# A change to a kernel

A Trainium2 kernel in Tile for eight cores. Each change is traced through the code before it is run; then its result is given, and at the end why.

## The inputs

From the reference program:

~~~python
D_MODEL = 2048
BATCH = 1
SEQ = 256
DEPTH = 1
CHUNK = 64
EPS = 1e-5
HEAD_DIM = 64
N_HEADS = 32
N_KV = 8
GQ = N_HEADS // N_KV
WINDOW = 128
WIN_CHUNKS = WINDOW // CHUNK
Q_DIM = N_HEADS * HEAD_DIM
KV_DIM = N_KV * HEAD_DIM
SSD_EXPAND = 2
D_INNER = SSD_EXPAND * D_MODEL
SSD_HEAD_DIM = 64
SSD_HEADS = D_INNER // SSD_HEAD_DIM
SSD_GROUPS = 8
D_STATE = 128
CONV_K = 4
CONV_DIM = D_INNER + 2 * SSD_GROUPS * D_STATE
SSD_CHUNK = CHUNK
D_FF = 4 * D_MODEL
N_BRANCH = 2
SPLIT_SIZES = (Q_DIM, KV_DIM, KV_DIM, D_INNER, CONV_DIM, SSD_HEADS, N_BRANCH * D_MODEL)
SPLIT_IDX = tuple(int(i) for i in np.cumsum(SPLIT_SIZES)[:-1])
D_IN_PROJ = int(sum(SPLIT_SIZES))
kernel_name = "hybrid_swa_sink_alibi_ssd_gated_merge"
_drawn_inputs = setup_float32
def setup_float32(seed: int = 0) -> dict:
    key = jax.random.key(0)
    ks = jax.random.split(key, 20)
    f32 = jnp.float32
    nrm = lambda k, shape, s: jax.random.normal(k, shape, f32) * s
    dt0 = jnp.exp(jax.random.uniform(ks[8], (SSD_HEADS,), f32) * (math.log(0.1) - math.log(0.001)) + math.log(0.001))
    return {
        "x": nrm(ks[0], (BATCH, SEQ, D_MODEL), 1.0),
        "norm1_w": 1.0 + nrm(ks[1], (D_MODEL,), 0.02),
        "w_in": nrm(ks[2], (D_MODEL, D_IN_PROJ), D_MODEL ** -0.5),
        "gate_bias": nrm(ks[3], (N_BRANCH * D_MODEL,), 0.02),
        "attn_sinks": nrm(ks[4], (N_HEADS,), 1.0),
        "w_o_attn": nrm(ks[5], (Q_DIM, D_MODEL), Q_DIM ** -0.5),
        "conv_w": nrm(ks[6], (CONV_K, CONV_DIM), CONV_K ** -0.5),
        "conv_b": nrm(ks[7], (CONV_DIM,), 0.02),
        "dt_bias": dt0 + jnp.log(-jnp.expm1(-dt0)),
        "a_log": jnp.log(jax.random.uniform(ks[9], (SSD_HEADS,), f32, 1.0, 16.0)),
        "d_skip": 1.0 + nrm(ks[10], (SSD_HEADS,), 0.02),
        "ssd_norm_w": 1.0 + nrm(ks[11], (D_INNER,), 0.02),
        "w_o_ssd": nrm(ks[12], (D_INNER, D_MODEL), D_INNER ** -0.5),
        "w_out": nrm(ks[13], (D_MODEL, D_MODEL), D_MODEL ** -0.5),
        "norm2_w": 1.0 + nrm(ks[14], (D_MODEL,), 0.02),
        "w_up": nrm(ks[15], (D_MODEL, D_FF), D_MODEL ** -0.5),
        "w_down": nrm(ks[16], (D_FF, D_MODEL), D_FF ** -0.5),
        "norm_final_w": 1.0 + nrm(ks[17], (D_MODEL,), 0.02),
    }
def setup_float32(seed=0):
    import zlib
    import numpy as np
    out = dict(_drawn_inputs(seed))
    spreads = {}
    factors = {'norm1_w': 3.313,
     'gate_bias': 8.0,
     'attn_sinks': 29.536,
     'conv_b': 3.928,
     'd_skip': 200.0,
     'ssd_norm_w': 16.241,
     'norm2_w': 10.053,
     'norm_final_w': 22.412}
    for name, (base, spread) in spreads.items():
        noise = np.random.default_rng([zlib.crc32(name.encode()), seed]).standard_normal(out[name].shape)
        drawn = base * np.exp(spread * noise) if base else spread * noise
        out[name] = __import__('jax').numpy.asarray(drawn.astype(out[name].dtype))
    for name, factor in factors.items():
        out[name] = (out[name] * factor).astype(out[name].dtype)
    return out
def setup_inputs():
    return {k: jnp.asarray(v).astype(jnp.bfloat16) for k, v in setup_float32(0).items()}
~~~

## The kernel

This version passes the check below. Parts that the changes do not touch are left out, as marked.

~~~python
import numpy as np
import ml_dtypes
from concourse import mybir, bass
BF = mybir.dt.bfloat16
F32 = mybir.dt.float32
A = mybir.AluOpType
AF = mybir.ActivationFunctionType
AX = mybir.AxisListType
ET = mybir.EngineType
G8 = [list(range(8))]
EPS = 1e-5
OQ, OK_, OV, OZ, OXS, OB, OC, ODT, OGA, OGS = (
    0, 2048, 2560, 3072, 7168, 11264, 12288, 13312, 13376, 15424)
def input_shard_spec():
    C = ("core_a", "core_b", "hbm")
    return {
        "attn_sinks": (C,), "dt_bias": (C,), "a_log": (C,), "d_skip": (C,),
        "ssd_norm_w": (C,), "norm2_w": (C,),
        "w_o_attn": (None, C), "w_o_ssd": (None, C), "w_out": (None, C),
        "w_up": (None, C), "w_down": (C, None),
    }
def _consts():
    bf = ml_dtypes.bfloat16
    j = np.arange(128)
    ident = np.eye(128)
    u1 = (j[:, None] > j[None, :]).astype(np.float64)
    tri = (j[:, None] <= j[None, :]).astype(np.float64)
    blk = (j[:, None] // 8 == j[None, :] // 8).astype(np.float64)
    c2 = np.concatenate([u1, tri], 1).astype(bf)
    BIG = 1e30
    da = np.full((128, 128), BIG)
    db = np.zeros((128, 128))
    for q in range(128):
        qi = q % 64
        if q < 64:
            da[q, :64] = np.abs(qi - np.arange(64))
        else:
            da[q] = np.abs(64 + qi - j)
        db[q] = np.abs(64 + qi - j)
    dist = np.concatenate([da, db], 1).astype(bf)
    slopes = (2.0 ** (-8.0 * np.arange(1, 33, dtype=np.float64) / 32)).astype(np.float32)
    return ident.astype(bf), c2, blk.astype(bf), dist, (-slopes).reshape(8, 4)
def kernel(tc, ins, outs):
    from contextlib import ExitStack
    with ExitStack() as es:
        _body(tc, ins, outs, es)
def _body(tc, ins, outs, es):
    nc = tc.nc
    out = outs[0]
    ident_np, c2_np, blk_np, dist_np, nslopes = _consts()
    ident_d = nc.inline_tensor(ident_np, name="ident_d")
    c2_d = nc.inline_tensor(c2_np, name="c2_d")
    blk_d = nc.inline_tensor(blk_np, name="blk_d")
    dist_d = nc.inline_tensor(dist_np, name="dist_d")
    slope_d = nc.inline_tensor(nslopes, name="slope_d")
    x_in = ins["x"]
    w_in = ins["w_in"]
    pid_s = nc.sync.partition_id()
    pid_t = nc.tensor.partition_id()
    pid_g = nc.gpsimd.partition_id()
    es.enter_context(tc.manual_schedule())
    wp = es.enter_context(tc.sbuf_pool(name="wp", bufs=1))
    cp = es.enter_context(tc.sbuf_pool(name="cp", bufs=1))
    wk = es.enter_context(tc.sbuf_pool(name="wk", bufs=2))
    wk1 = es.enter_context(tc.sbuf_pool(name="wk1", bufs=1))
    pm = es.enter_context(tc.psum_pool(name="pm", bufs=4))
    pa = es.enter_context(tc.psum_pool(name="pa", bufs=4))
    def mm_ps(name):
        return pm.tile([128, 512], F32, name=name, tag="mm")
    def ax_ps(name, shape=(128, 512), dt=F32):
        return pa.tile(list(shape), dt, name=name, tag="ax")
    def w1k(shape, dt, name):
        return wk.tile(shape, dt, name=name, tag="w1k", bufs=7)
    def w2k(shape, dt, name):
        return wk.tile(shape, dt, name=name, tag="w2k", bufs=7)
    V_, S_, G_, T_ = nc.vector, nc.scalar, nc.gpsimd, nc.tensor
    hsl = [slice(0, 128), slice(128, 256)]
    DEPTH = 3
    hold = None
    stream = []
    def wdma(dst, src):
        nonlocal hold
        i = nc.sync.dma_start(out=dst, in_=src)
        if len(stream) >= DEPTH:
            tc.add_manual_dep(i.ins, stream[-DEPTH].ins.name,
                              mybir.DependencyInfo(mybir.DependencyClass.Sync, mybir.DependencyReason.DATA),
                              reason="weight stream depth")
        if hold is not None:
            tc.add_manual_dep(i.ins, hold.ins.name,
                              mybir.DependencyInfo(mybir.DependencyClass.Sync, mybir.DependencyReason.DATA),
                              reason="weights behind exchange")
        stream.append(i)
    def wload(dst, src, nk, step):
        for k in range(0, nk, step):
            wdma(dst[:, k:k + step, :], src[k * 128:(k + step) * 128, :].rearrange("(k p) c -> p k c", p=128))
    def wcols(dst, off, n, step=16):
        for k in range(0, 16, step):
            wdma(dst[:, k:k + step, :],
                 w_in[k * 128:(k + step) * 128, bass.ds(pid_s * n + off, n)].rearrange("(k p) c -> p k c", p=128))
    ident = cp.tile([128, 128], BF, name="ident")
    S_.dma_start(out=ident[:], in_=ident_d[:, :])
    n1r = cp.tile([16, 128], BF, name="n1r")
    S_.dma_start(out=n1r[:], in_=ins["norm1_w"][:].rearrange("(j c) -> j c", c=128))
    x_t = wk1.tile([128, 2, 2048], BF, name="x_t", tag="t8b")
    for h in range(2):
        for c in range(2):
            cs = slice(c * 1024, (c + 1) * 1024)
            (nc.sync, S_)[c].dma_start(out=x_t[:, h, cs], in_=x_in[0, h * 128:(h + 1) * 128, cs])
    warm = cp.tile([128, 512], BF, name="warm")
    V_.memset(warm[:], 0.0)
    ps_w = ax_ps("ps_warm")
    def warm_pe(n):
        for i in range(n):
            T_.matmul(ps_w[:], warm[:, 0:128], warm[:], start=True, stop=True)
    warm_pe(8)
    eps0 = cp.tile([128, 2], F32, name="eps0")
    V_.memset(eps0[:], 1.0)
    S_.activation(eps0[:, 1:2], eps0[:, 0:1], AF.Square)
    dtb = cp.tile([128, 8], BF, name="dtb")
    S_.dma_start(out=dtb[:], in_=ins["dt_bias"][:].partition_broadcast(128))
    dsk = cp.tile([128, 8], BF, name="dsk")
    S_.dma_start(out=dsk[:], in_=ins["d_skip"][:].partition_broadcast(128))
    alog = cp.tile([128, 8], BF, name="alog")
    S_.dma_start(out=alog[:], in_=ins["a_log"][:].partition_broadcast(128))
    cw5 = cp.tile([5, 768], BF, name="cw5")
    cwd, cbd = ins["conv_w"], ins["conv_b"]
    for o, n, off in ((0, 512, 0), (512, 128, 4096), (640, 128, 5120)):
        G_.dma_start(out=cw5[0:4, o:o + n], in_=cwd[:, bass.ds(pid_g * n + off, n)])
        G_.dma_start(out=cw5[4:5, o:o + n], in_=cbd[bass.ds(pid_g * n + off, n)].rearrange("(t c) -> t c", t=1))
    nslope = cp.tile([128, 4], F32, name="nslope")
    G_.dma_start(out=nslope[:], in_=slope_d[bass.ds(pid_g, 1), :].rearrange("a b -> (a b)").partition_broadcast(128))
    w_dt = wp.tile([128, 16, 8], BF, name="w_dt")
    w_xs = wp.tile([128, 16, 512], BF, name="w_xs", tag="sA")
    w_bqk = wp.tile([128, 16, 640], BF, name="w_bqk", tag="sD")
    w_z = wp.tile([128, 16, 512], BF, name="w_z", tag="sB")
    w_g = wp.tile([128, 16, 512], BF, name="w_g", tag="sC")
    def xs_cols(c):
        for k, n in ((0, 2), (2, 2), (4, 4), (8, 8)) if c == 0 else ((0, 8), (8, 8)):
            wdma(w_xs[:, k:k + n, c * 256:(c + 1) * 256],
                 w_in[k * 128:(k + n) * 128, bass.ds(pid_s * 512 + (OXS + c * 256), 256)]
                 .rearrange("(k p) c -> p k c", p=128))
    xs_cols(0)
    wcols(w_dt[:], ODT, 8)
    dist = cp.tile([128, 2, 128], BF, name="dist")
    nc.sync.dma_start(out=dist[:], in_=dist_d[:, :].rearrange("p (h c) -> p h c", h=2))
    xs_cols(1)
    c2 = cp.tile([128, 2, 128], BF, name="c2")
    nc.sync.dma_start(out=c2[:], in_=c2_d[:, :].rearrange("p (a b) -> p a b", a=2))
    u1, tri = (c2[:, i, :] for i in range(2))
    wcols(w_bqk[:, :, 0:128], OB, 128, 8)
    wcols(w_bqk[:, :, 128:256], OC, 128, 8)
    sink = cp.tile([128, 4], BF, name="sink")
    nc.sync.dma_start(out=sink[:], in_=ins["attn_sinks"][:].partition_broadcast(128))
    wcols(w_bqk[:, :, 256:320], OK_, 64)
    wcols(w_bqk[:, :, 320:384], OV, 64)
    wcols(w_bqk[:, :, 384:640], OQ, 256, 8)
    wcols(w_z[:], OZ, 512, 4)
    wnr = cp.tile([4, 128], BF, name="wnr")
    nc.sync.dma_start(out=wnr[:], in_=ins["ssd_norm_w"][:].rearrange("(t c) -> t c", c=128))
    n2r = cp.tile([2, 128], BF, name="n2r")
    nc.sync.dma_start(out=n2r[:], in_=ins["norm2_w"][:].rearrange("(t c) -> t c", c=128))
    gbr = cp.tile([2, 256], BF, name="gbr")
    nc.sync.dma_start(out=gbr[:], in_=ins["gate_bias"][:].rearrange("(a c) -> a c", a=2)[:, bass.ds(pid_s * 256, 256)])
    wcols(w_g[:, :, 0:256], OGA, 256, 8)
    wcols(w_g[:, :, 256:512], OGS, 256, 8)
    w_os = wp.tile([128, 32, 256], BF, name="w_os", tag="sE")
    wload(w_os[:], ins["w_o_ssd"], 32, 8)
    w_oa = wp.tile([128, 16, 256], BF, name="w_oa")
    wload(w_oa[:], ins["w_o_attn"], 16, 8)
    w_out = wp.tile([128, 16, 256], BF, name="w_out")
    wload(w_out[:, 0:8, :], ins["w_out"][0:1024, :], 8, 8)
    ones_b = cp.tile([128, 128], BF, name="ones_b")
    G_.memset(ones_b[:], 1.0)
    mhalf = cp.tile([128, 2], F32, name="mhalf")
    G_.memset(mhalf[:], -0.5)
    kz = wk1.tile([128, 2, 256], BF, name="kz")
    G_.memset(kz[:], 0.0)
    ss = cp.tile([128, 2], F32, name="ss")
    hT = wk1.tile([128, 16, 256], BF, name="hT", tag="t8a")
    xps = [pm.tile([128, 8, 128], BF, name=f"xps{h}", tag="mm") for h in range(2)]
    xpk = [pm.tile([128, 4, 256], BF, name=f"xpk{i}", tag="mm") for i in range(2)]
    def square(h):
        junk = wk1.tile([128, 2048], BF, name="junk", tag="t4")
        S_.activation(junk[:], x_t[:, h, :], AF.Square, accum_out=ss[:, h:h + 1])
    def x_tr(h, k):
        dst = xps[h][:, k, :] if k < 8 else xpk[k // 4 - 2][:, k % 4, hsl[h]]
        T_.transpose(dst, x_t[:, h, k * 128:(k + 1) * 128], ident[:])
    def hT_copy(h, i):
        V_.tensor_tensor(out=hT[:, i * 4:i * 4 + 4, hsl[h]], in0=xps[h][:, i * 4:i * 4 + 4, :],
                         in1=w1c[:, i * 4:i * 4 + 4].unsqueeze(2).to_broadcast([128, 4, 128]), op=A.mult)
    for k in range(8):
        x_tr(0, k)
    ps = ax_ps("ps_w1", (128, 16), BF)
    T_.transpose(ps[:], n1r[:], ident[0:16, 0:16])
    w1c = cp.tile([128, 16], F32, name="w1c")
    V_.tensor_copy(w1c[:], ps[:])
# ... lines 197 to 203 left out
    for h in range(2):
        for c in range(2):
            T_.transpose(ps_xo[:, c, hsl[h]], x_t[:, h, bass.ds(pid_t * 256 + c * 128, 128)], ident[:])
    warm_pe(1)
    for i in range(2):
        for h in range(2):
            hT_copy(h, i)
    for k in (8, 10):
        V_.tensor_tensor(out=hT[:, k:k + 2, :], in0=xpk[0][:, k - 8:k - 6, :],
                         in1=w1c[:, k:k + 2].unsqueeze(2).to_broadcast([128, 2, 256]), op=A.mult)
    for k in range(12, 16):
        S_.activation(hT[:, k, :], xpk[1][:, k - 12, :], AF.Copy, scale=w1c[:, k:k + 1])
    xT = wk1.tile([128, 2, 256], BF, name="xT")
    S_.copy(xT[:], ps_xo[:])
    var = cp.tile([128, 2], F32, name="var")
    G_.tensor_scalar(out=var[:], in0=ss[:], scalar1=1.0 / 2048, scalar2=EPS, op0=A.mult, op1=A.add)
    rstd = cp.tile([128, 2], F32, name="rstd")
    G_.tensor_tensor(out=rstd[:], in0=var[:], in1=mhalf[:], op=A.pow)
    rhi_b = cp.tile([128, 2], BF, name="rhi_b")
    V_.tensor_copy(rhi_b[:], rstd[:])
    rhl = cp.tile([128, 2, 2], F32, name="rhl")
    V_.tensor_copy(rhl[:, 0, :], rhi_b[:])
    V_.tensor_tensor(out=rhl[:, 1, :], in0=rstd[:], in1=rhl[:, 0, :], op=A.subtract)
    dg = wk1.tile([128, 2, 2, 128], BF, name="dg")
    for i in range(2):
        for h in range(2):
            V_.tensor_scalar(out=dg[:, i, h, :], in0=ident[:], scalar1=rhl[:, i, h:h + 1], scalar2=None, op0=A.mult)
    rstdh = cp.tile([128, 2], F32, name="rstdh")
    V_.tensor_scalar(out=rstdh[:], in0=rstd[:], scalar1=0.5, scalar2=None, op0=A.mult)
    rq = cp.tile([128, 2], F32, name="rq")
    V_.tensor_scalar(out=rq[:], in0=rstd[:], scalar1=0.125, scalar2=None, op0=A.mult)
    bias = wk1.tile([128, 2, 4, 128], F32, name="bias", tag="t4")
    for h in range(2):
        for gi in range(4):
            G_.tensor_scalar(out=bias[:, h, gi, :], in0=dist[:, h, :], scalar1=nslope[:, gi:gi + 1],
                             scalar2=None, op0=A.mult)
    xcT = wk1.tile([128, 6, 256], BF, name="xcT")
    rbc = cp.tile([128, 256], F32, name="rbc")
    def proj(name, w, cs):
        p = mm_ps(name)
        for k in range(16):
            T_.matmul(p[:, 0:256], w[:, k, cs], hT[:, k, :], start=(k == 0), stop=(k == 15))
        return p
    def proj2(name, w, c0, part, ps=mm_ps):
        if part == 0:
            proj2.p = [ps(name + "a"), ps(name + "b")]
        for k in range(part * 8, part * 8 + 8):
            for c in range(2):
                T_.matmul(proj2.p[c][:, 0:256], w[:, k, c0 + c * 128:c0 + c * 128 + 128], hT[:, k, :],
                          start=(k == 0), stop=(k == 15))
        return proj2.p
    cu_, acc_, th_ = {}, {}, {}
    def cu(t, p):
        u = w1k([128, 256], F32, "cu")
        V_.tensor_tensor(out=u[:], in0=p[:, 0:256], in1=rbc[:], op=A.mult)
        acc = w1k([128, 256], F32, "cacc")
        S_.activation(acc[:], u[:], AF.Identity, scale=par[:, t, 3:4], bias=par[:, t, 4:5])
        cu_[t], acc_[t] = u, acc
    def tap(t, k):
        s = 3 - k
        u, acc = cu_[t], acc_[t]
        V_.scalar_tensor_tensor(out=acc[:, s:], in0=u[:, :256 - s], scalar=par[:, t, k:k + 1],
                                in1=acc[:, s:], op0=A.mult, op1=A.add)
        if k == 2:
            th = w1k([128, 256], F32, "cth")
            S_.activation(th[:], acc[:], AF.Tanh)
            th_[t] = th
    def fin_c(t):
        V_.scalar_tensor_tensor(out=xcT[:, t, :], in0=th_[t][:], scalar=1.0, in1=acc_[t][:], op0=A.add, op1=A.mult)
    def cstep(t, p):
        tap(t, 0)
        cu(t + 1, p)
        tap(t, 1)
        fin_c(t - 1)
        tap(t, 2)
    def send(cc, dst, src, sem, pat, mode="repeat"):
        inc = cc.remote_dma_broadcast_einops(dst, src, remote_sem=sem, **{mode: pat})
        cc.wait_inc(sem, inc, acquire=[dst])
    evst = wp.tile([128, 16, 512], BF, name="evst", tag="sA")
    evs = [evst[:, 8 * h:8 * h + 8, :].rearrange("p r (c t) -> p r c t", c=4) for h in range(2)]
    evat = wk1.tile([128, 8, 512], BF, name="evat", tag="t8b")
    eva = evat[:].rearrange("p r (c t) -> p r c t", c=2)
    proj2("p_xa", w_xs, 0, 0, ax_ps)
    E = []
    def seg(h):
        e = w2k([128, 8, 128], BF, "E")
        for i in range(2):
            ps = ax_ps("ps_seg")
            T_.matmul(ps[:], u1, segr[h][:, i * 4:(i + 1) * 4, :].rearrange("p r l -> p (r l)"), start=True, stop=True)
            S_.activation(e[:, i * 4:(i + 1) * 4, :].rearrange("p r l -> p (r l)"), ps[:], AF.Exp)
        E.append(e)
    p0, p1 = proj2("p_xa", w_xs, 0, 1)
    ps = ax_ps("ps_rbc")
    for i in range(2):
        T_.matmul(ps[:, 0:256], ones_b[:], dg[:, i, :, :].rearrange("p h c -> p (h c)"), start=(i == 0), stop=(i == 1))
    V_.tensor_copy(rbc[:], ps[:, 0:256])
    ps = ax_ps("ps_par", (128, 6, 8), BF)
    for t in range(6):
        T_.transpose(ps[:, t, 0:5], cw5[:, t * 128:(t + 1) * 128], ident[0:5, 0:5])
    par = cp.tile([128, 6, 5], F32, name="par")
    V_.tensor_scalar(out=par[:], in0=ps[:, :, 0:5], scalar1=0.5, scalar2=None, op0=A.mult)
    expA = wk1.tile([128, 8], F32, name="expA")
    S_.activation(expA[:], alog[:], AF.Exp)
    ps_dt = mm_ps("ps_dt")
    for h in range(2):
        for k in range(16):
            T_.matmul(ps_dt[:, h * 8:h * 8 + 8], hT[:, k, hsl[h]], w_dt[:, k, :], start=(k == 0), stop=(k == 15))
    vdt = wk1.tile([128, 2, 8], F32, name="vdt")
    nab = wk1.tile([128, 2, 8], F32, name="nab")
    eab = wk1.tile([128, 2, 8], F32, name="eab")
    lab = wk1.tile([128, 2, 8], F32, name="lab")
    dt = wk1.tile([128, 2, 8], F32, name="dt")
    a_t = wk1.tile([128, 2, 8], F32, name="a_t")
    a_b = wk1.tile([128, 2, 8], BF, name="a_b")
    cu(0, p0)
    for h in range(2):
        V_.scalar_tensor_tensor(out=vdt[:, h, :], in0=ps_dt[:, h * 8:h * 8 + 8], scalar=rstd[:, h:h + 1],
                                in1=dtb[:], op0=A.mult, op1=A.add)
    cu(1, p1)
    V_.scalar_tensor_tensor(out=nab[:], in0=vdt[:], scalar=-1.0, in1=vdt[:], op0=A.mult, op1=A.min)
# ... lines 324 to 332 left out
    tap(1, 2)
    V_.scalar_tensor_tensor(out=dt[:], in0=vdt[:], scalar=0.0, in1=lab[:], op0=A.max, op1=A.add)
    cu(2, p2)
    V_.scalar_tensor_tensor(out=a_t[:], in0=dt[:], scalar=-1.0,
                            in1=expA[:].unsqueeze(1).to_broadcast([128, 2, 8]), op0=A.mult, op1=A.mult)
    fin_c(0)
    V_.tensor_copy(a_b[:], a_t[:])
    segr = []
    for h in range(2):
        sg = w2k([128, 8, 128], BF, "segr")
        G_.tensor_tensor(out=sg[:], in0=tri.unsqueeze(1).to_broadcast([128, 8, 128]),
                         in1=a_t[:, h, :].unsqueeze(2).to_broadcast([128, 8, 128]), op=A.mult)
        segr.append(sg)
    cu(3, p3)
    fin_c(1)
    pB = proj("p_B", w_bqk, slice(0, 128))
    for k in range(3):
        tap(2, k)
        tap(3, k)
    pC = proj("p_C", w_bqk, slice(128, 256))
    cu(4, pB)
    fin_c(2)
    fin_c(3)
    seg(0)
    seg(1)
    tap(4, 0)
    tap(4, 1)
    cu(5, pC)
    tap(4, 2)
    tap(5, 0)
    fin_c(4)
    tap(5, 1)
    tap(5, 2)
    fin_c(5)
    qT = wk1.tile([128, 2, 256], BF, name="qT")
    def q_tile(c, mid=None):
        p_q = mm_ps(f"p_q{c}")
        for k in range(16):
            T_.matmul(p_q[:, 0:256], w_bqk[:, k, 384 + c * 128:512 + c * 128], hT[:, k, :], start=(k == 0), stop=(k == 15))
            if k == 7 and mid is not None:
                r = mid()
        S_.copy(qT[:, c, :], p_q[:, 0:256])
        return r if mid is not None else None
    M, X, xD = [], [], []
    def ssd_pre(h):
        ps = ax_ps("ps_cb")
        T_.matmul(ps[:, 0:128], xcT[:, 4, hsl[h]], xcT[:, 5, hsl[h]], start=True, stop=True)
        CBm = wk.tile([128, 128], BF, name="CBm", tag="CBm")
        V_.tensor_tensor(out=CBm[:], in0=ps[:, 0:128], in1=tri, op=A.mult)
        ps = ax_ps("ps_tr", (128, 640), BF)
        n = 5 if h == 0 else 4
        for t in range(n):
            T_.transpose(ps[:, t * 128:(t + 1) * 128], xcT[:, t, hsl[h]], ident[:])
        x = w1k([128, 8, 64], BF, "X")
        V_.tensor_tensor(out=x[:], in0=ps[:, 0:512].rearrange("p (r d) -> p r d", r=8),
                         in1=dt[:, h, :].unsqueeze(2).to_broadcast([128, 8, 64]), op=A.mult)
        X.append(x)
        m = w2k([128, 8, 128], BF, "M")
        V_.tensor_tensor(out=m[:], in0=E[h][:], in1=CBm[:].unsqueeze(1).to_broadcast([128, 8, 128]), op=A.mult)
        M.append(m)
        if h == 0:
            bt = wk1.tile([128, 128], BF, name="Bt")
            S_.copy(bt[:], ps[:, 512:640])
            xd = wk1.tile([128, 8, 64], BF, name="Xd")
            G_.tensor_tensor(out=xd[:], in0=x[:], in1=edec[:, 0:8].unsqueeze(2).to_broadcast([128, 8, 64]), op=A.mult)
        xt = w1k([128, 8, 64], BF, "xt")
        S_.copy(xt[:], ps[:, 0:512].rearrange("p (r d) -> p r d", r=8))
        xd_ = wk1.tile([128, 8, 64], F32, name=f"xD{h}")
        G_.tensor_tensor(out=xd_[:], in0=xt[:], in1=dsk[:].unsqueeze(2).to_broadcast([128, 8, 64]), op=A.mult)
        xD.append(xd_)
        if h == 0:
            return bt, xd
    def vtr():
        ps = ax_ps("ps_v", (128, 3, 64), BF)
        for i, t0 in enumerate((0, 64, 128)):
            T_.transpose(ps[:, i, :], kvT[64:128, t0:t0 + 128], ident[64:128, 64:128])
        v = wk1.tile([128, 3, 64], BF, name="V")
        V_.tensor_copy(v[:], ps[:])
        return v
    def y_mm(h):
        py = mm_ps("p_y")
        for r in range(8):
            T_.matmul(py[:, r * 64:(r + 1) * 64], M[h][:, r, :], X[h][:, r, :], start=(r == 0), stop=(r == 7),
                      skip_group_check=True)
        ysb = wk1.tile([128, 512], F32, name=f"ysb{h}")
        add = xD[0][:].rearrange("p r d -> p (r d)") if h == 0 else offs[:]
        V_.tensor_tensor(out=ysb[:], in0=py[:], in1=add, op=A.add)
        return ysb
    def scores(h):
        ps = ax_ps("ps_s")
        for gi in range(4):
            if h == 0:
                T_.matmul(ps[:, gi * 128:(gi + 1) * 128], qT[:, gi // 2, 0:128],
                          kz[:, gi % 2, 0:128], start=True, stop=True)
            else:
                for c in range(2):
                    T_.matmul(ps[c * 64:(c + 1) * 64, gi * 128:(gi + 1) * 128],
                              qT[:, gi // 2, 128 + c * 64:192 + c * 64],
                              kz[:, gi % 2, 64 + c * 64:192 + c * 64], start=True, stop=True)
        s = w2k([128, 4, 128], F32, "s_sb")
        V_.scalar_tensor_tensor(out=s[:], in0=ps[:].rearrange("p (g k) -> p g k", g=4), scalar=rq[:, h:h + 1],
                                in1=bias[:, h, :, :], op0=A.mult, op1=A.add)
        mx = wk.tile([128, 4], F32, name="mx", tag="mx")
        V_.tensor_reduce(out=mx[:], in_=s[:], axis=AX.X, op=A.max)
        nmx = wk.tile([128, 4], F32, name="nmx", tag="nmx")
        V_.tensor_tensor(out=mx[:], in0=mx[:], in1=sink[:], op=A.max)
        V_.tensor_scalar(out=nmx[:], in0=mx[:], scalar1=-1.0, scalar2=None, op0=A.mult)
        se = wk.tile([128, 4], F32, name="se", tag="se")
        V_.tensor_tensor(out=se[:], in0=nmx[:], in1=sink[:], op=A.add)
        P = w1k([128, 4, 128], BF, "P")
        sm = wk.tile([128, 4], F32, name="sm", tag="sm")
        for gi in range(4):
            S_.activation(P[:, gi, :], s[:, gi, :], AF.Exp, bias=nmx[:, gi:gi + 1], accum_out=sm[:, gi:gi + 1])
        es_ = wk.tile([128, 4], F32, name="es_", tag="es_")
        S_.activation(es_[:], se[:], AF.Exp)
        return P, sm, es_
    def probs(P, sm, es_):
        V_.tensor_tensor(out=sm[:], in0=sm[:], in1=es_[:], op=A.add)
        rd = wk.tile([128, 4], F32, name="rd", tag="rd")
        V_.reciprocal(rd[:], sm[:])
        for gi in range(4):
            V_.tensor_scalar(out=P[:, gi, :], in0=P[:, gi, :], scalar1=rd[:, gi:gi + 1], scalar2=None, op0=A.mult)
        return P
    yaT = wk1.tile([128, 2, 256], BF, name="yaT")
    def attn_pt(P):
        ps = ax_ps("ps_pt", (128, 4, 128), BF)
        for gi in range(4):
            T_.transpose(ps[:, gi, :], P[:, gi, :], ident[:])
        pT = w1k([128, 4, 128], BF, "pT")
        V_.tensor_copy(pT[:], ps[:])
        return pT
    def attn_out(h, pT):
        po_ = ax_ps("ps_o", (128, 2, 128))
        pTv = pT[:].rearrange("k (c a) q -> k a c q", a=2)
        for par_ in range(2):
            for c in range(2):
                vi = 0 if h == 0 else 1 + c
                T_.matmul(po_[par_ * 64:(par_ + 1) * 64, :, c * 64:(c + 1) * 64], V[:, vi, :],
                          pTv[:, par_, :, c * 64:(c + 1) * 64], start=(c == 0), stop=(c == 1),
                          skip_group_check=True)
        S_.copy(yaT[:, :, hsl[h]], po_[:])
    ssy = cp.tile([128, 2], F32, name="ssy")
    vy = cp.tile([128, 2], F32, name="vy")
    ry = cp.tile([128, 2], F32, name="ry")
    pz = []
    def z_mm(q, only=None, k0=0, k1=4):
        if q == 0 and k0 == 0:
            pz.extend([mm_ps("p_z0"), mm_ps("p_z1")])
        for k in range(q * 4 + k0, q * 4 + k1):
            for h in range(2) if only is None else (only,):
                T_.matmul(pz[h][:], hT[:, k, hsl[h]], w_z[:, k, :], start=(k == 0), stop=(k == 15))
    def z_act(h, pz):
        return z_act2(h, pz, z_th(h, pz))
    def z_th(h, pz):
        thz = w2k([128, 512], F32, "thz")
        S_.activation(thz[:], pz[:], AF.Tanh, scale=rstdh[:, h:h + 1])
        return thz
    def z_act2(h, pz, thz):
        sz = w2k([128, 512], F32, "sz")
        V_.scalar_tensor_tensor(out=sz[:], in0=thz[:], scalar=1.0, in1=pz[:], op0=A.add, op1=A.mult)
        return sz
    def gnorm1(h, ysb, sz):
        yz = w2k([128, 512], F32, "yz")
        V_.scalar_tensor_tensor(out=yz[:], in0=ysb[:], scalar=rstd[:, h:h + 1], in1=sz[:], op0=A.mult, op1=A.mult)
        jk = w1k([128, 512], BF, "jk")
        S_.activation(jk[:], yz[:], AF.Square, accum_out=ssy[:, h:h + 1])
        return yz
    def gnorm2(h, yz):
        V_.tensor_scalar(out=vy[:, h:h + 1], in0=ssy[:, h:h + 1], scalar1=1.0 / 512, scalar2=4 * EPS,
                         op0=A.mult, op1=A.add)
        G_.tensor_tensor(out=ry[:, h:h + 1], in0=vy[:, h:h + 1], in1=mhalf[:, 0:1], op=A.pow)
        yn = w1k([128, 512], BF, "yn")
        V_.tensor_scalar(out=yn[:], in0=yz[:], scalar1=ry[:, h:h + 1], scalar2=None, op0=A.mult)
        return yn
    yt_op = []
    def y_tr(h, yn):
        ps = ax_ps("ps_yt", (128, 4, 128), BF)
        for t in range(4):
            T_.transpose(ps[:, t, :], yn[:, t * 128:(t + 1) * 128], ident[:])
        yt = wk1.tile([128, 4, 128], BF, name=f"yt{h}")
        yt_op.append(V_.tensor_tensor(out=yt[:], in0=ps[:], in1=wnc[:].unsqueeze(2).to_broadcast([128, 4, 128]),
                                      op=A.mult))
        return yt
    tg = wk1.tile([128, 4, 256], F32, name="tg", tag="t4")
    def gate_mm(c, k0=0, k1=16):
        if k0 == 0:
            pgs.append(mm_ps(f"p_g{c}"))
        for k in range(k0, k1):
            T_.matmul(pgs[c][:, 0:256], w_g[:, k, c * 128:(c + 1) * 128], hT[:, k, :], start=(k == 0), stop=(k == 15))
    pgs = []
    def gate_post(c):
        pg = pgs[c]
        ug = w1k([128, 256], F32, "ug")
        V_.tensor_tensor(out=ug[:], in0=pg[:, 0:256], in1=rbc[:], op=A.mult)
        gc = (c % 2) * 2 + c // 2
        S_.activation(tg[:, c, :], ug[:], AF.Tanh, scale=0.5, bias=par2[:, gc:gc + 1])
    ev2 = wk1.tile([128, 2, 8, 256], BF, name="ev2")
    ev3 = wk1.tile([128, 2, 8, 256], BF, name="ev3")
    x2o = [wk1.tile([128, 256], BF, name=f"x2o{h}") for h in range(2)]
    e1 = tc.collective(replica_groups=G8, sems=12, stream="a",
                       shared_outs=[evst[:], evat[:], ev2[:], ev3[:], x2o[0][:], x2o[1][:]])
    cc = e1.__enter__()
    s0, s1, s2 = cc.sems[9:12]
    p_kv = proj("p_kv", w_bqk, slice(256, 384))
    ps = ax_ps("ps_dec")
    T_.matmul(ps[:, 0:8], u1, a_b[:, 0, :], start=True, stop=True)
    T_.matmul(ps[:, 8:16], tri, a_b[:, 1, :], start=True, stop=True)
    edec = wk1.tile([128, 16], F32, name="edec")
    S_.activation(edec[:], ps[:, 0:16], AF.Exp)
    kvT = wk1.tile([128, 256], BF, name="kvT")
    V_.tensor_tensor(out=kvT[:], in0=p_kv[:, 0:256], in1=rbc[:], op=A.mult)
    S_.copy(kz[64:128, 1, :], kvT[0:64, :])
    V_.tensor_copy(kz[0:64, 0, :], kvT[0:64, :])
    q_tile(0)
    bt, xd = q_tile(1, lambda: ssd_pre(0))
    V = vtr()
    z_mm(0, k1=1)
    sA = scores(0)
    z_mm(0, k0=1)
    state = wk1.tile([128, 512], BF, name="state")
    ps = ax_ps("ps_st")
    T_.matmul(ps[:], bt[:], xd[:].rearrange("p r d -> p (r d)"), start=True, stop=True)
    S_.copy(state[:], ps[:])
    sB = scores(1)
    ssd_pre(1)
    z_mm(1)
    ysb0 = y_mm(0)
    ps_off = ax_ps("ps_off")
    T_.matmul(ps_off[:], xcT[:, 5, hsl[1]], state[:], start=True, stop=True)
    P0 = probs(*sA)
    z_mm(2)
    pT0 = attn_pt(P0)
    offs = w2k([128, 512], F32, "offs")
    V_.tensor_tensor(out=offs[:].rearrange("p (r d) -> p r d", r=8), in0=ps_off[:].rearrange("p (r d) -> p r d", r=8),
                     in1=edec[:, 8:16].unsqueeze(2).to_broadcast([128, 8, 64]), op=A.mult)
    G_.tensor_tensor(out=offs[:], in0=offs[:], in1=xD[1][:].rearrange("p r d -> p (r d)"), op=A.add)
    P1 = probs(*sB)
    ysb1 = y_mm(1)
    z_mm(3, 0)
    attn_out(0, pT0)
    z_mm(3, 1)
    pT1 = attn_pt(P1)
    gate_mm(0, 0, 6)
# ... lines 576 to 582 left out
    ps = ax_ps("ps_r2", (128, 12), BF)
    T_.transpose(ps[:, 8:12], wnr[:], ident[0:4, 0:4])
    for c in range(2):
        T_.transpose(ps[:, 2 * c:2 * c + 2], gbr[:, c * 128:(c + 1) * 128], ident[0:2, 0:2])
    T_.transpose(ps[:, 4:6], n2r[:], ident[0:2, 0:2])
    wnc = cp.tile([128, 4], F32, name="wnc")
    V_.tensor_copy(wnc[:], ps[:, 8:12])
    par2 = cp.tile([128, 6], F32, name="par2")
    V_.tensor_scalar(out=par2[:], in0=ps[:, 0:6], scalar1=0.5, scalar2=None, op0=A.mult)
    gate_mm(0, 6, 16)
    gate_mm(1)
# ... lines 594 to 605 left out
    xw2 = wk1.tile([128, 2, 256], F32, name="xw2")
    for c in range(2):
        V_.tensor_scalar(out=xw2[:, c, :], in0=xT[:, c, :], scalar1=par2[:, 4 + c:5 + c],
                         scalar2=2.0, op0=A.mult, op1=A.mult)
    w_up = [wp.tile([128, 16, 512], BF, name="w_up0", tag="sD"), wp.tile([128, 16, 512], BF, name="w_up1", tag="sB")]
    w_dn = [wp.tile([128, 2, 8, 512], BF, name="w_dn0", tag="sC"), wp.tile([128, 2, 8, 512], BF, name="w_dn1", tag="sE")]
# ... lines 612 to 614 left out
    wload(w_up[0][:, 0:8, :], ins["w_up"][0:1024, 0:512], 8, 4)
    hold = None
    ga = wk1.tile([128, 2, 256], F32, name="ga")
    def ya():
        pya = mm_ps("p_ya")
        for k in range(16):
            for c in range(2):
                T_.matmul(pya[:, c * 256:(c + 1) * 256], w_oa[:, k, c * 128:(c + 1) * 128],
                          eva[:, k // 2, k % 2, :], start=(k == 0 and c == 0), stop=(k == 15), skip_group_check=True)
        V_.scalar_tensor_tensor(out=ga[:], in0=tg[:, 0:2, :], scalar=1.0,
                                in1=pya[:].rearrange("p (c t) -> p c t", c=2), op0=A.add, op1=A.mult)
    def ys(h):
        pys = mm_ps("p_ys")
        for k in range(32):
            for c in range(2):
                T_.matmul(pys[:, c * 128:(c + 1) * 128], w_os[:, k, c * 128:(c + 1) * 128],
                          evs[h][:, k // 4, k % 4, :], start=(k == 0 and c == 0), stop=(k == 31), skip_group_check=True)
        gs = w1k([128, 2, 128], F32, "gs")
        V_.scalar_tensor_tensor(out=gs[:], in0=tg[:, 2:4, hsl[h]], scalar=1.0,
                                in1=pys[:, 0:256].rearrange("p (c t) -> p c t", c=2), op0=A.add, op1=A.mult)
        return gs
    def up0_part(after, k0, k1):
        nonlocal hold
        hold = after
        for k in range(k0, k1, 2):
            wload(w_up[0][:, k:k + 2, :], ins["w_up"][k * 128:(k + 2) * 128, 0:512], 2, 2)
        hold = None
    def merge(cc, h, gs):
        m = wk1.tile([128, 2, 128], BF, name=f"mT{h}")
        up0_part(V_.tensor_tensor(out=m[:], in0=gs[:], in1=ga[:, :, hsl[h]], op=A.add), 8, 10)
        send(cc, ev2[:, h, :, :].rearrange("p r (c t) -> p r c t", c=2), m[:], cc.sems[h], "R p c t -> S p R c t")
    ya()
    if True:
        merge(cc, 0, ys(0))
        m = wk1.tile([128, 2, 128], BF, name="mT1")
# ... lines 650 to 663 left out
    for h in range(2):
        h2 = wk1.tile([128, 2, 128], BF, name=f"h2T{h}")
        x2T = wk.tile([128, 2, 128], BF, name="x2T", tag="x2T")
        po = [mm_ps("p_out"), mm_ps("p_out")]
        def out_mm(c, n0, n1):
            for n in range(n0, n1):
                k = ev2_order[n]
                T_.matmul(po[c][:, 0:128], w_out[:, k, c * 128:(c + 1) * 128],
                          ev2[:, h, k // 2, (k % 2) * 128:(k % 2) * 128 + 128], start=(n == 0), stop=(n == 15))
# ... lines 673 to 685 left out
                                    op0=A.mult, op1=A.add)
        x2Ts.append(x2T)
    hold = h2_op[1]
    wload(w_up[1][:], ins["w_up"][:, 512:1024], 16, 4)
    hold = None
    w3 = cp.tile([128, 256], BF, name="w3")
    nc.sync.dma_start(out=w3[:], in_=ins["norm_final_w"][:].rearrange("(b c) -> b c", b=8).unsqueeze(0)
                      .to_broadcast([16, 8, 256]))
    blk = cp.tile([128, 128], BF, name="blk")
    nc.sync.dma_start(out=blk[:], in_=blk_d[:, :])
    wall = cp.tile([128, 8, 128], BF, name="wall")
    G_.memset(wall[:], 0.0)
    for n in range(4):
        wload(w_dn[n // 2][:, n % 2, :, :], ins["w_down"][:, n * 512:(n + 1) * 512], 8, 4)
    actT = [wk1.tile([128, 8, 128], BF, name=f"actT{h}") for h in range(2)]
    def up(b, h):
        pu = mm_ps("p_up")
        order = list(range(0, 12, 2)) + list(range(1, 12, 2)) + list(range(12, 16)) if (b, h) == (0, 0) else range(16)
        for n, k in enumerate(order):
            for f in range(4):
                T_.matmul(pu[:, f * 128:(f + 1) * 128], w_up[b][:, k, f * 128:(f + 1) * 128],
                          ev3[:, h, k // 2, (k % 2) * 128:(k % 2) * 128 + 128],
                          start=(n == 0 and f == 0), stop=(n == 15), skip_group_check=True)
        rl = w2k([128, 4, 128], F32, "rl")
        S_.activation(rl[:].rearrange("p f t -> p (f t)"), pu[:], AF.Relu)
        V_.tensor_tensor(out=actT[h][:, b * 4:(b + 1) * 4, :], in0=rl[:], in1=rl[:], op=A.mult)
    up(0, 0)
    for h in range(2):
        x2T = x2Ts[h]
        ps = ax_ps("ps_x2", (128, 256), BF)
        for c in range(2):
            T_.transpose(ps[:, c * 128:(c + 1) * 128], x2T[:, c, :], ident[:])
        k_ = wk1.tile([128, 256], BF, name=f"x2k{h}")
        S_.copy(k_[:], ps[:])
        x2k.append(k_)
        send(cc, x2o[h][:], k_[:], cc.sems[7 + h], "R (S p) c -> S (p R) c", "rearrange")
    e1.__exit__(None, None, None)
    up(0, 1)
    up(1, 0)
    up(1, 1)
    blkf = cp.tile([128, 128], F32, name="blkf")
    V_.tensor_copy(blkf[:], blk[:])
    for b in range(8):
        V_.tensor_copy(wall[:, b, b:128:8], blk[:, b:128:8])
    fin = cp.tile([128, 2, 8], F32, name="fin")
    nf = cp.tile([128, 3, 2], F32, name="nf")
    for h in range(2):
        j1 = wk.tile([128, 256], BF, name="j1", tag="j1")
        S_.activation(j1[:], x2o[h][:], AF.Square, accum_out=nf[:, 0, h:h + 1])
    epsc = cp.tile([128, 2], F32, name="epsc")
    G_.memset(epsc[:], EPS)
    S_.activation(epsc[:, 1:2], epsc[:, 0:1], AF.Sqrt)
    def norm2_factors():
        ps = ax_ps("ps_f1")
        T_.matmul(ps[:, 0:2], blkf[:], nf[:, 0, :], start=True, stop=True)
        V_.tensor_scalar(out=nf[:, 1, :], in0=ps[:, 0:2], scalar1=1.0 / 2048, scalar2=EPS, op0=A.mult, op1=A.add)
        V_.scalar_tensor_tensor(out=nf[:, 2, :], in0=nf[:, 1, :], scalar=EPS, in1=nf[:, 1, :], op0=A.mult, op1=A.mult)
    dns = wk1.tile([128, 2, 2048], BF, name="dns", tag="t8a")
    ev5 = wp.tile([128, 16, 512], BF, name="ev5", tag="sA")
    rv = ev5[:, 0:4, :].rearrange("p a c -> p (a c)")
    ev4 = [ev5[:, 8 + 4 * h:12 + 4 * h, :].rearrange("p a (b c) -> p (a b) c", b=2) for h in range(2)]
    def down(h, n, c0=0, c1=512, mid=None, act=None):
        ns = slice(n * 512 + c0, n * 512 + c1)
        pd = mm_ps("p_dn")
        for k in range(8):
            T_.matmul(pd[:, c0:c1], actT[h][:, k, :], w_dn[n // 2][:, n % 2, k, c0:c1], start=(k == 0), stop=(k == 7))
            if k == 2 and mid is not None:
                mid()
        if n % 2 == 0 if act is None else act:
            S_.copy(dns[:, h, ns], pd[:, c0:c1])
        else:
            V_.tensor_copy(dns[:, h, ns], pd[:, c0:c1])
    def a2a(cc, sem, c0, c1):
        send(cc, rv[:, c0:c1], dns[:, 1, c0:c1], sem, "R (S p) c -> S (p R) c", "rearrange")
    def final(h, x3w):
        f = fin[:, h, :]
        ps = ax_ps("ps_f2")
        T_.matmul(ps[:, 0:1], blkf[:], f[:, 3:4], start=True, stop=True)
        S_.activation(f[:, 4:5], ps[:, 0:1], AF.Sqrt, scale=1.0 / 2048, bias=nf[:, 2, h:h + 1])
        V_.reciprocal(f[:, 5:6], f[:, 4:5])
        o = wk1.tile([128, 256], BF, name=f"o{h}")
        V_.tensor_scalar(out=o[:], in0=x3w[:], scalar1=f[:, 5:6], scalar2=None, op0=A.mult)
        return o
    def gather(cc, h, o, sem, p0, p1):
        send(cc, ev4[h][p0:p1], o[p0:p1, :], sem, "R p c -> S p R c")
    def store(eng, h, p0, p1):
        dst = out[0, h * 128:(h + 1) * 128, :].rearrange("(r p) (b c) -> (p b) r c", r=8, b=8)
        eng.dma_start(out=dst[p0:p1], in_=ev4[h][p0:p1])
    def x3_a():
        f = fin[:, 0, :]
        x3 = w1k([128, 256], F32, "x3")
        V_.scalar_tensor_tensor(out=x3[:], in0=x2o[0][:], scalar=nf[:, 1, 0:1], in1=red[:], op0=A.mult, op1=A.add)
        j1 = wk.tile([128, 256], BF, name="j1", tag="j1")
        S_.activation(j1[:], x3[:], AF.Square, accum_out=f[:, 3:4])
        x3w = w1k([128, 256], F32, "x3w")
        V_.tensor_tensor(out=x3w[:], in0=x3[:], in1=w3[:], op=A.mult)
        return x3w
    red = wk1.tile([128, 256], BF, name="red")
# ... lines 784 to 787 left out
    V_.tensor_scalar(out=rs[:], in0=x2o[1][:], scalar1=nf[:, 1, 1:2], scalar2=None, op0=A.mult)
    rhi = wk1.tile([128, 256], BF, name="rhi")
    V_.tensor_copy(rhi[:], rs[:])
    rlo = wk1.tile([128, 256], BF, name="rlo")
    V_.tensor_tensor(out=rlo[:], in0=rs[:], in1=rhi[:], op=A.subtract)
# ... lines 793 to 798 left out
    with tc.collective(replica_groups=G8, shared_outs=[ev5[:]], sems=12, stream="e") as cc:
# ... lines 800 to 821 left out
        j1 = wk.tile([128, 256], BF, name="j1", tag="j1")
        S_.activation(j1[:], ps[:, 0:256], AF.Square, accum_out=fin[:, 1, 3:4])
        x3w = w1k([128, 256], F32, "x3w")
        V_.tensor_tensor(out=x3w[:], in0=ps[:, 0:256], in1=w3[:], op=A.mult)
# ... lines 826 to 831 left out
~~~

## The check

Each version is built for the chip and then run in the instruction-level simulator with its race detector on. The run must end, and the outputs must be finite and agree with the reference within bounds. A version can fail by a data race, a semaphore race, a deadlock, NaN or inf, wrong values, a read of memory that it has not written, or a refusal by the build. The simulator fills memory that was never written with NaN and refuses most reads of bytes that still belong to an earlier tile. Tile gives a tile its slot at its first write; tiles of one tag take their slots in the order in which the code first writes them, while other ready work may be reordered; a deadlock over slots is found when the kernel is built. The race detector takes semaphore waits and drains, with what follows from them, as order. Queue order serves between TensorE's matmuls and transposes, except in the row-tile case below; on another engine it does not order a compute instruction's write after an earlier compute instruction's read, whatever the distance. It also counts as data races, when nothing orders them, two engines on one PSUM bank and 32-partition quadrant, reads included; two matmuls from different row tiles of one tiling mode into one bank and quadrant; and two Pool instructions in which different Q7 cores both read or both write the same 16 partitions, the cores being counted from each operand's start partition. A wait on an engine's compute instruction covers its earlier compute instructions. Most reads of SBUF or PSUM bytes last written under another tensor's name are refused, padding included.

## Change 1, to the kernel above

~~~diff
--- before.py
+++ after.py
@@ -1,5 +1,4 @@
 import numpy as np
-import ml_dtypes
 from concourse import mybir, bass
 BF = mybir.dt.bfloat16
 F32 = mybir.dt.float32
@@ -19,27 +18,7 @@
         "w_o_attn": (None, C), "w_o_ssd": (None, C), "w_out": (None, C),
         "w_up": (None, C), "w_down": (C, None),
     }
-def _consts():
-    bf = ml_dtypes.bfloat16
-    j = np.arange(128)
-    ident = np.eye(128)
-    u1 = (j[:, None] > j[None, :]).astype(np.float64)
-    tri = (j[:, None] <= j[None, :]).astype(np.float64)
-    blk = (j[:, None] // 8 == j[None, :] // 8).astype(np.float64)
-    c2 = np.concatenate([u1, tri], 1).astype(bf)
-    BIG = 1e30
-    da = np.full((128, 128), BIG)
-    db = np.zeros((128, 128))
-    for q in range(128):
-        qi = q % 64
-        if q < 64:
-            da[q, :64] = np.abs(qi - np.arange(64))
-        else:
-            da[q] = np.abs(64 + qi - j)
-        db[q] = np.abs(64 + qi - j)
-    dist = np.concatenate([da, db], 1).astype(bf)
-    slopes = (2.0 ** (-8.0 * np.arange(1, 33, dtype=np.float64) / 32)).astype(np.float32)
-    return ident.astype(bf), c2, blk.astype(bf), dist, (-slopes).reshape(8, 4)
+NSLOPES = -(2.0 ** (-8.0 * np.arange(1, 33, dtype=np.float64) / 32)).astype(np.float32).reshape(8, 4)
 def kernel(tc, ins, outs):
     from contextlib import ExitStack
     with ExitStack() as es:
@@ -47,12 +26,7 @@
 def _body(tc, ins, outs, es):
     nc = tc.nc
     out = outs[0]
-    ident_np, c2_np, blk_np, dist_np, nslopes = _consts()
-    ident_d = nc.inline_tensor(ident_np, name="ident_d")
-    c2_d = nc.inline_tensor(c2_np, name="c2_d")
-    blk_d = nc.inline_tensor(blk_np, name="blk_d")
-    dist_d = nc.inline_tensor(dist_np, name="dist_d")
-    slope_d = nc.inline_tensor(nslopes, name="slope_d")
+    slope_d = nc.inline_tensor(NSLOPES, name="slope_d")
     x_in = ins["x"]
     w_in = ins["w_in"]
     pid_s = nc.sync.partition_id()
@@ -81,7 +55,7 @@
     def wdma(dst, src):
         nonlocal hold
         i = nc.sync.dma_start(out=dst, in_=src)
-        if len(stream) >= DEPTH:
+        if len(stream) >= 6:
             tc.add_manual_dep(i.ins, stream[-DEPTH].ins.name,
                               mybir.DependencyInfo(mybir.DependencyClass.Sync, mybir.DependencyReason.DATA),
                               reason="weight stream depth")
@@ -97,8 +71,11 @@
         for k in range(0, 16, step):
             wdma(dst[:, k:k + step, :],
                  w_in[k * 128:(k + step) * 128, bass.ds(pid_s * n + off, n)].rearrange("(k p) c -> p k c", p=128))
+    ones_b = cp.tile([128, 128], BF, name="ones_b")
+    G_.memset(ones_b[:], 1.0)
     ident = cp.tile([128, 128], BF, name="ident")
-    S_.dma_start(out=ident[:], in_=ident_d[:, :])
+    G_.affine_select(out=ident[:], in_=ones_b[:], pattern=[[-1, 128]], compare_op=A.is_equal, fill=0.0, base=0,
+                     channel_multiplier=1)
     n1r = cp.tile([16, 128], BF, name="n1r")
     S_.dma_start(out=n1r[:], in_=ins["norm1_w"][:].rearrange("(j c) -> j c", c=128))
     x_t = wk1.tile([128, 2, 2048], BF, name="x_t", tag="t8b")
@@ -131,9 +108,9 @@
     G_.dma_start(out=nslope[:], in_=slope_d[bass.ds(pid_g, 1), :].rearrange("a b -> (a b)").partition_broadcast(128))
     w_dt = wp.tile([128, 16, 8], BF, name="w_dt")
     w_xs = wp.tile([128, 16, 512], BF, name="w_xs", tag="sA")
-    w_bqk = wp.tile([128, 16, 640], BF, name="w_bqk", tag="sD")
+    w_bqk = wp.tile([128, 16, 384], BF, name="w_bqk", tag="sD")
+    w_bc = wp.tile([128, 16, 256], BF, name="w_bc", tag="sC")
     w_z = wp.tile([128, 16, 512], BF, name="w_z", tag="sB")
-    w_g = wp.tile([128, 16, 512], BF, name="w_g", tag="sC")
     def xs_cols(c):
         for k, n in ((0, 2), (2, 2), (4, 4), (8, 8)) if c == 0 else ((0, 8), (8, 8)):
             wdma(w_xs[:, k:k + n, c * 256:(c + 1) * 256],
@@ -141,19 +118,14 @@
                  .rearrange("(k p) c -> p k c", p=128))
     xs_cols(0)
     wcols(w_dt[:], ODT, 8)
-    dist = cp.tile([128, 2, 128], BF, name="dist")
-    nc.sync.dma_start(out=dist[:], in_=dist_d[:, :].rearrange("p (h c) -> p h c", h=2))
     xs_cols(1)
-    c2 = cp.tile([128, 2, 128], BF, name="c2")
-    nc.sync.dma_start(out=c2[:], in_=c2_d[:, :].rearrange("p (a b) -> p a b", a=2))
-    u1, tri = (c2[:, i, :] for i in range(2))
-    wcols(w_bqk[:, :, 0:128], OB, 128, 8)
-    wcols(w_bqk[:, :, 128:256], OC, 128, 8)
+    wcols(w_bc[:, :, 0:128], OB, 128, 8)
+    wcols(w_bc[:, :, 128:256], OC, 128, 8)
     sink = cp.tile([128, 4], BF, name="sink")
     nc.sync.dma_start(out=sink[:], in_=ins["attn_sinks"][:].partition_broadcast(128))
-    wcols(w_bqk[:, :, 256:320], OK_, 64)
-    wcols(w_bqk[:, :, 320:384], OV, 64)
-    wcols(w_bqk[:, :, 384:640], OQ, 256, 8)
+    wcols(w_bqk[:, :, 128:384], OQ, 256, 8)
+    wcols(w_bqk[:, :, 0:64], OK_, 64)
+    wcols(w_bqk[:, :, 64:128], OV, 64)
     wcols(w_z[:], OZ, 512, 4)
     wnr = cp.tile([4, 128], BF, name="wnr")
     nc.sync.dma_start(out=wnr[:], in_=ins["ssd_norm_w"][:].rearrange("(t c) -> t c", c=128))
@@ -161,6 +133,7 @@
     nc.sync.dma_start(out=n2r[:], in_=ins["norm2_w"][:].rearrange("(t c) -> t c", c=128))
     gbr = cp.tile([2, 256], BF, name="gbr")
     nc.sync.dma_start(out=gbr[:], in_=ins["gate_bias"][:].rearrange("(a c) -> a c", a=2)[:, bass.ds(pid_s * 256, 256)])
+    w_g = wp.tile([128, 16, 512], BF, name="w_g", tag="sC")
     wcols(w_g[:, :, 0:256], OGA, 256, 8)
     wcols(w_g[:, :, 256:512], OGS, 256, 8)
     w_os = wp.tile([128, 32, 256], BF, name="w_os", tag="sE")
@@ -169,8 +142,18 @@
     wload(w_oa[:], ins["w_o_attn"], 16, 8)
     w_out = wp.tile([128, 16, 256], BF, name="w_out")
     wload(w_out[:, 0:8, :], ins["w_out"][0:1024, :], 8, 8)
-    ones_b = cp.tile([128, 128], BF, name="ones_b")
-    G_.memset(ones_b[:], 1.0)
+    c2 = cp.tile([128, 2, 128], BF, name="c2")
+    u1, tri = (c2[:, i, :] for i in range(2))
+    G_.affine_select(out=u1, in_=ones_b[:], pattern=[[-1, 128]], compare_op=A.is_gt, fill=0.0, base=0,
+                     channel_multiplier=1)
+    G_.affine_select(out=tri, in_=ones_b[:], pattern=[[1, 128]], compare_op=A.is_ge, fill=0.0, base=0,
+                     channel_multiplier=-1)
+    pos = cp.tile([128, 2, 128], F32, name="pos")
+    G_.iota(pos[:], pattern=[[0, 2], [-1, 128]], base=0, channel_multiplier=1, allow_small_or_imprecise_dtypes=True)
+    G_.iota(pos[0:64, 1, :], pattern=[[-1, 128]], base=64, channel_multiplier=1, allow_small_or_imprecise_dtypes=True)
+    dist = cp.tile([128, 2, 128], F32, name="dist")
+    V_.scalar_tensor_tensor(out=dist[:], in0=pos[:], scalar=-1.0, in1=pos[:], op0=A.mult, op1=A.max)
+    G_.memset(dist[0:64, 0, 64:128], 1e30)
     mhalf = cp.tile([128, 2], F32, name="mhalf")
     G_.memset(mhalf[:], -0.5)
     kz = wk1.tile([128, 2, 256], BF, name="kz")
@@ -345,11 +328,11 @@
         segr.append(sg)
     cu(3, p3)
     fin_c(1)
-    pB = proj("p_B", w_bqk, slice(0, 128))
+    pB = proj("p_B", w_bc, slice(0, 128))
     for k in range(3):
         tap(2, k)
         tap(3, k)
-    pC = proj("p_C", w_bqk, slice(128, 256))
+    pC = proj("p_C", w_bc, slice(128, 256))
     cu(4, pB)
     fin_c(2)
     fin_c(3)
@@ -368,7 +351,7 @@
     def q_tile(c, mid=None):
         p_q = mm_ps(f"p_q{c}")
         for k in range(16):
-            T_.matmul(p_q[:, 0:256], w_bqk[:, k, 384 + c * 128:512 + c * 128], hT[:, k, :], start=(k == 0), stop=(k == 15))
+            T_.matmul(p_q[:, 0:256], w_bqk[:, k, 128 + c * 128:256 + c * 128], hT[:, k, :], start=(k == 0), stop=(k == 15))
             if k == 7 and mid is not None:
                 r = mid()
         S_.copy(qT[:, c, :], p_q[:, 0:256])
@@ -533,22 +516,23 @@
                        shared_outs=[evst[:], evat[:], ev2[:], ev3[:], x2o[0][:], x2o[1][:]])
     cc = e1.__enter__()
     s0, s1, s2 = cc.sems[9:12]
-    p_kv = proj("p_kv", w_bqk, slice(256, 384))
+    q_tile(0)
     ps = ax_ps("ps_dec")
     T_.matmul(ps[:, 0:8], u1, a_b[:, 0, :], start=True, stop=True)
     T_.matmul(ps[:, 8:16], tri, a_b[:, 1, :], start=True, stop=True)
     edec = wk1.tile([128, 16], F32, name="edec")
     S_.activation(edec[:], ps[:, 0:16], AF.Exp)
+    bt, xd = q_tile(1, lambda: ssd_pre(0))
+    p_kv = proj("p_kv", w_bqk, slice(0, 128))
     kvT = wk1.tile([128, 256], BF, name="kvT")
     V_.tensor_tensor(out=kvT[:], in0=p_kv[:, 0:256], in1=rbc[:], op=A.mult)
     S_.copy(kz[64:128, 1, :], kvT[0:64, :])
     V_.tensor_copy(kz[0:64, 0, :], kvT[0:64, :])
-    q_tile(0)
-    bt, xd = q_tile(1, lambda: ssd_pre(0))
+    z_mm(0, k1=1)
     V = vtr()
-    z_mm(0, k1=1)
+    z_mm(0, k0=1, k1=2)
     sA = scores(0)
-    z_mm(0, k0=1)
+    z_mm(0, k0=2)
     state = wk1.tile([128, 512], BF, name="state")
     ps = ax_ps("ps_st")
     T_.matmul(ps[:], bt[:], xd[:].rearrange("p r d -> p (r d)"), start=True, stop=True)
@@ -692,7 +676,10 @@
     nc.sync.dma_start(out=w3[:], in_=ins["norm_final_w"][:].rearrange("(b c) -> b c", b=8).unsqueeze(0)
                       .to_broadcast([16, 8, 256]))
     blk = cp.tile([128, 128], BF, name="blk")
-    nc.sync.dma_start(out=blk[:], in_=blk_d[:, :])
+    G_.affine_select(out=blk[:], in_=ones_b[:], pattern=[[-8, 16], [0, 8]], compare_op=A.is_ge, fill=0.0, base=0,
+                     channel_multiplier=1)
+    G_.affine_select(out=blk[:], in_=blk[:], pattern=[[8, 16], [0, 8]], compare_op=A.is_ge, fill=0.0, base=7,
+                     channel_multiplier=-1)
     wall = cp.tile([128, 8, 128], BF, name="wall")
     G_.memset(wall[:], 0.0)
     for n in range(4):
~~~

### Trace

1. The diff in order.
 - `_consts` and `ml_dtypes` go, and `NSLOPES` at module level replaces them. Four inline DRAM tensors (ident, c2, blk, dist) vanish.
 - `wdma`: the throttle starts at `len(stream) >= 6` instead of 3; the index stays `stream[-DEPTH]`.
 - `ones_b` moves up. `ident` is made by a Pool `affine_select`.
 - `w_bqk` (tag sD) shrinks from 640 to 384 columns. New `w_bc` (sC, 256 columns) takes B and C. `w_g` (sC) is now declared after it.
 - Column offsets in `w_bqk`: K 0:64, V 64:128, Q 128:384.
 - `c2`, `pos` and `dist` (now F32) are computed on Pool and Vector. `mhalf` and `kz` follow.
 - `p_B`, `p_C`, `q_tile` and `p_kv` read new columns. `q_tile(0)`, `ps_dec` and `q_tile(1)` move before `p_kv`, and `z_mm(0)` is cut in three.
 - `blk` comes from two `affine_select` instructions.

2. Slopes. In `-(2.0 ** ...).astype(np.float32).reshape(8, 4)` the method calls bind before the minus, so the result is the negated (8,4) float32 array, equal to the old `(-slopes).reshape(8, 4)`. `slope_d` is still an inline tensor read by `bass.ds(pid_g, 1)`. The printed lines name no removed array any more. This closes.

3. Throttle. For DMA number 6 (len 6) the dependency is on `stream[-3]`, number 3; for number 7 it is number 4. Numbers 3, 4 and 5, which formerly waited on 0, 1 and 2, now wait on none. Could the missing dependencies expose a race? The first six writes are the four `w_xs` pieces of `xs_cols(0)`, `w_dt`, and the first piece of `xs_cols(1)`. They go to disjoint regions of fresh tiles, and the reader's wait comes from the data dependency, not from this edge. It is pacing only.

4. `ident`. The value is base + p − i, kept where it equals 0, else fill 0.0. So `ident[p,p] = 1` and the rest is 0, as `np.eye`. The source `ones_b` is written by `G_.memset(ones_b[:], 1.0)` just before. Both Pool instructions start at partition 0 over 128 partitions, so each core reads its own 16 partitions. The Trainium skill's GPSIMD page warns only when a core reads what a different core wrote in the preceding Pool instruction. All operands are SBUF, which Pool may access. The transposes wait on the tile.

5. `u1` and `tri`. `u1`: p − i > 0 keeps 1, matching `j[:, None] > j[None, :]`. `tri`: i − p >= 0 keeps 1, matching p <= i. They write halves 0 and 1 of `c2`. Are the names bound before use? First readers are `segr` (`tri`) and `seg` (`u1`), both far below. `c2` is still [128,2,128], so the slices have the old shape.

6. `dist`. The first iota gives p − j in both halves. The second overwrites `pos[0:64, 1, :]` with 64 + p − j. Trials: q=0, h=0, j=5: |−5| = 5, old |0−5| = 5. q=100, h=0, j=20: 80, old |64+36−20| = 80. q=10, h=1, j=127: |74−127| = 53, old the same. q=127, h=1, j=0: 127. The memset puts 1e30 into rows 0–63, columns 64–127 of half 0, where `da` kept BIG. `max(-pos, pos)` is the absolute value.
 Could the memset run before the Vector write or `bias` before the memset? Both are overlaps on one tile, so Tile makes the waits: Vector waits for both iotas, Pool memset for Vector, and the Pool `bias` instructions for it. Both iotas and the memset start at partition 0, so rows 0–63 belong to the same cores each time. F32 with a per-partition F32 scalar is legal; 1e30 times a slope below 1 stays finite in F32, and Exp makes it 0. The two Vector inputs start in one quadrant. This closes.

7. Space. `dist` rises from 512 to 1024 bytes per partition, `pos` adds 1024. sD falls from 20480 (640 columns) to 16384 bytes, set by `w_up0`. sC is 16384 by `w_g`, and `w_bc` takes 8192 within it. The net is −2560 bytes, so no space fault follows.

8. The sC slot. Tile order is `w_bc`, `w_g`, `w_dn0`. `wcols(w_g[:, :, 0:256], OGA, 256, 8)` is issued on the sync queue before the code's `pB = proj("p_B", w_bc, ...)`. Is this a deadlock over the slot? The `w_g` DMA must wait until `pC`'s last matmul. Behind it on sync stand `w_os`, `w_oa`, `w_out`, and later `w_up`, `w3`, `w_dn`. What must finish before `pC`: `hT` (from `x_t`, `n1r`), `dtb`, `w_xs`, `w_dt`, `w_bc`, all earlier on sync or on the Activation queue; `cw5` by Pool; `c2` and `dist` no longer come by DMA. `proj` waits also for mm slots: for `pB` freed by the `hT` copies, for `pC` that of `ps_dt`, freed by Vector's `vdt` instructions, which need `dtb` and `rstd` and stand behind `rbc` and `par` on Vector. None of these needs a DMA behind `w_g`. The PE queue before `pC` reads no `w_g`, `w_os`, `w_oa` or `w_out` in printed lines; lines 197–203 and 324–332 are left out. The tag's first writes keep code order, and nothing found up to `pC` needs a DMA behind `w_g`, so the wait goes one way only.

9. Could `w_g` bytes land while `pC` reads? The slot changes hands after the release of `w_bc`, which depends on all its accessors. `gate_mm(0, 0, 6)` comes later on the PE and waits for `w_g`. For `w_dn0`, the readers of `w_g` precede it in code. Nothing opens here.

10. Column offsets. Q: `128 + c * 128 : 256 + c * 128` gives 128:256 and 256:384. KV: `slice(0, 128)` yields K on rows 0–63 and V on 64–127, what `kz` and `vtr` (`kvT[64:128, ...]`) expect. B is `w_bc` 0:128, C 128:256. All match the loads.

11. Reordered PE work. `ssd_pre(0)` reads `edec`, `dt`, `E`, `xcT`: `edec` is now made after `q_tile(0)` and before `q_tile(1)`, so it is bound and written. mm tiles in order: pB, pC, p_q0, p_q1, p_kv, p_z0, p_z1. With four slots, p_kv needs pB read (`cu(4, pB)`), p_z0 needs pC (`cu(5, pC)`), p_z1 needs p_q0 copied by Scalar. Scalar's queue has that copy before `edec`, and waits on nothing behind p_z1. The ax tiles ps_dec, ps_cb, ps_tr, ps_v, ps_s rotate with their readers ahead on other engines. `kvT` is a wk1 tile, so the w1k and w2k orders are unaltered.

12. `z_mm(0)`. Calls cover k 0, then 1, then 2 and 3. `pz.extend` fires only at k0 == 0, once. `start` at k=0 and `stop` at k=15 remain single per half. `vtr` and `scores(0)` come after `kvT` and both `kz` copies in code, so the waits exist.

13. `blk`. First select keeps p >= 8a; second keeps 8a + 7 − p >= 0, in place. With a = column // 8, this is 8a <= p <= 8a+7, equal blocks. Example p=9: a=1 only. The pattern has 16×8 = 128 elements against a flat [128,128] view; the counts agree, and the Trainium skill does not say whether a builder wants equal ranks. In-place reads and writes stay on the same cores, and Vector's `blkf` and `wall` copies wait. `ones_b` is never rewritten.

14. Weighing. No value, slot cycle or unordered access was found. The riskiest new access is the `w_g` load into the slot of `w_bc`; it closes because everything up to `pC` depends only on DMAs ahead of it. Residual doubt is the rank of the `blk` pattern and operand rules of `affine_select`. The forecast is a pass.

Verdict before the run: it passes the check (chance of passing: 84 in 100).

### Result

The version passed the check.

## Why change 1 passed

A near version was refused by the build:

~~~text
ValueError: Not enough space for pool "wk1" with 72.125 kb per partition, max_allocated=0 in MemoryType.SB. There was 71.8125 kb per partition left
Pool allocated at kernel.py:51
~~~

From that version to this one (the hunks that bear on the fault; 3 others are left out):

~~~diff
--- before.py
+++ after.py
@@ -109,7 +109,7 @@
     w_dt = wp.tile([128, 16, 8], BF, name="w_dt")
     w_xs = wp.tile([128, 16, 512], BF, name="w_xs", tag="sA")
-    w_bqk = wp.tile([128, 16, 640], BF, name="w_bqk", tag="sD")
+    w_bqk = wp.tile([128, 16, 384], BF, name="w_bqk", tag="sD")
+    w_bc = wp.tile([128, 16, 256], BF, name="w_bc", tag="sC")
     w_z = wp.tile([128, 16, 512], BF, name="w_z", tag="sB")
-    w_g = wp.tile([128, 16, 512], BF, name="w_g", tag="sC")
     def xs_cols(c):
         for k, n in ((0, 2), (2, 2), (4, 4), (8, 8)) if c == 0 else ((0, 8), (8, 8)):
@@ -134,4 +134,5 @@
     gbr = cp.tile([2, 256], BF, name="gbr")
     nc.sync.dma_start(out=gbr[:], in_=ins["gate_bias"][:].rearrange("(a c) -> a c", a=2)[:, bass.ds(pid_s * 256, 256)])
+    w_g = wp.tile([128, 16, 512], BF, name="w_g", tag="sC")
     wcols(w_g[:, :, 0:256], OGA, 256, 8)
     wcols(w_g[:, :, 256:512], OGS, 256, 8)
@@ -328,9 +329,9 @@
     cu(3, p3)
     fin_c(1)
-    pB = proj("p_B", w_bqk, slice(0, 128))
+    pB = proj("p_B", w_bc, slice(0, 128))
     for k in range(3):
         tap(2, k)
         tap(3, k)
-    pC = proj("p_C", w_bqk, slice(128, 256))
+    pC = proj("p_C", w_bc, slice(128, 256))
     cu(4, pB)
     fin_c(2)
~~~

The passing version holds on space and on slot order. `w_bqk = wp.tile([128, 16, 384], BF, name="w_bqk", tag="sD")` needs 12288 bytes per partition, so the sD slot is sized by `w_up0`, 16384. The near version's 640 columns need 20480 bytes and set the slot. `w_bc`, 8192 bytes, lies inside the sC slot that `w_g` already sizes at 16384. The sizing rule comes from the Tile pool: tags share slots sized to their largest tile.

The message reports `wk1` needing 72.125 kb with 71.8125 kb left, 320 bytes short. The split frees 4096 bytes, so about 3776 remain if nothing else differs; the diff shows no other size. `wk1` is named because it is the pool that no longer fits, though the bytes that the repair frees are in `wp`. The likely source of the shortage is `dist` in F32 (512 bytes more) and the new `pos` (1024), both in `cp`.

Sharing sC brings an order risk. `w_g` is declared after `w_bc` is loaded, and its loads must wait for `pC = proj("p_C", w_bc, slice(128, 256))`. The printed operands of the work up to `pC` need no DMA issued behind `w_g`, so the wait runs one way. The pass agrees with that in the simulator; chip behaviour was not run.

The trace in hindsight. The forecast was right. Step 7 decided it, recounted: sD falls 20480 to 16384, `cp` gains 1536, net −2560; the near message shows that at least 320 of the 4096 freed bytes were needed. Step 8 closed the sC hand-over. Step 8 rested partly on the left-out lines 197–203 and 324–332, which it named. The pass settles for the build and simulator the doubts over the `blk` pattern's rank and the `affine_select` operands.

To carry over. When constants move on chip or grow in dtype, recount each tag's largest tile as well as the new tiles; when a tile is split to share another tag's slot, check that nothing its last reader needs is queued behind the next owner's load.
